# A change to a kernel

A Trainium2 kernel in Tile. Each change is traced through the code before it is run; then its result is given, and at the end why.

## The inputs

From the reference program:

~~~python
D_MODEL = 1024
BATCH = 1
SEQ = 512
DEPTH = 2
N_CONV_LAYERS = DEPTH // 2
N_ATTN_LAYERS = DEPTH - N_CONV_LAYERS
N_HEADS = 8
HEAD_DIM = D_MODEL // (2 * N_HEADS)
V_HEAD_DIM = 2 * HEAD_DIM
CONV_WIDTH = 31
FFN_CONV_WIDTH = 3
D_FF = ((8 * D_MODEL // 3 + 255) // 256) * 256
N_BUCKETS = 32
MAX_DISTANCE = 128
MAX_EXACT = N_BUCKETS // 2
Q_BLOCK = 128
EPS = 1e-6
DEPTH_2 = 1
A_HEADS = 8
A_HEAD_DIM = 64
A_WIDTH = A_HEADS * A_HEAD_DIM
IDX_HEADS = 4
IDX_DIM = 64
TOPK_MAX = 256
B_HEADS = 8
B_NOPE_DIM = 64
B_ROPE_DIM = 32
B_QK_DIM = B_NOPE_DIM + B_ROPE_DIM
B_V_DIM = 64
B_WIDTH = B_HEADS * B_V_DIM
Q_LORA = 256
KV_LORA = 128
ROPE_THETA = 10000.0
REL_BUCKETS = 32
REL_MAX_DIST = 128
N_BRANCHES = 2
D_FF_2 = 4 * D_MODEL
NEG_INF = -1e30
IN_SIZES = (A_WIDTH, A_HEAD_DIM, A_HEAD_DIM, IDX_HEADS * IDX_DIM, IDX_DIM, IDX_HEADS,
            Q_LORA, KV_LORA, B_ROPE_DIM, N_BRANCHES * D_MODEL)
D_IN = sum(IN_SIZES)
_drawn_inputs = setup_inputs
def setup_inputs(seed=0):
    out = dict(first_inputs(seed))
    for name, value in second_inputs(seed + 1).items():
        if name != "x":
            out[name + "_2"] = value
    return out
def setup_inputs(seed=0):
    import zlib
    import numpy as np
    out = dict(_drawn_inputs(seed))
    spreads = {}
    factors = {'cm_b1': 4.041,
     'cm_ln_b': 3.046,
     'lam': 3.021,
     'ffn_dwb': 3.052,
     'attn_norm_g_2': 7.311,
     'b_gate_2': 8.0,
     'q_latent_norm_g_2': 8.0,
     'kv_latent_norm_g_2': 8.0,
     'mlp_norm_g_2': 4.028,
     'final_norm_g_2': 2.769}
    for name, (base, spread) in spreads.items():
        noise = np.random.default_rng([zlib.crc32(name.encode()), seed]).standard_normal(out[name].shape)
        drawn = base * np.exp(spread * noise) if base else spread * noise
        out[name] = __import__('jax').numpy.asarray(drawn.astype(out[name].dtype))
    for name, factor in factors.items():
        out[name] = (out[name] * factor).astype(out[name].dtype)
    return out
~~~

## The kernel

This version passes the check below. Parts that the changes do not touch are left out, as marked.

~~~python
from contextlib import ExitStack
import itertools
import math
import concourse.bass as bass
import concourse.tile as tile
from concourse import mybir
from concourse._compat import with_exitstack
F32 = mybir.dt.float32
F32R = mybir.dt.float32r
BF16 = mybir.dt.bfloat16
I32 = mybir.dt.int32
AF = mybir.ActivationFunctionType
ALU = mybir.AluOpType
AX = mybir.AxisListType
PSUM = bass.MemoryType.PSUM
DRAM = bass.MemoryType.DRAM
S = 512
D = 1024
NT = 4
DFF = 2816
NF = DFF // 128
CW = 31
EPS = 1e-6
NEG = -1e30
SENT = -3.0e38
THR = [0, 1, 2, 3, 4, 5, 6, 7, 8, 9, 10, 11, 12, 13, 14, 15,
       16, 19, 21, 24, 27, 31, 35, 40, 46, 52, 59, 67, 77, 87, 99, 113]
LINIT = 0.8 - 0.6 * math.exp(-0.3 * 1)
PE_TAPS = [7, 3, 3, 7, 11, 19, 19, 22]
POOL_TAPS = [2, 3, 3, 1, 5, 0, 2, 2]
START_PAIRS = 3
START_POOL = False
START_GROUPS = [(0, 1), (1, 1), (2, 2), (4, 2), (6, 2)]
DELAY = 18
CONV_MOD = (2, 3, 5, 7)
FFN_MOD = ()
FFN_RATE = 2
INS = ['x', 'mod_w', 'mod_b', 'norm_g', 'cm_b2', 'lam', 'rel_bias', 'positions_2', 'rel_bias_2', 'final_norm_g_2']
class Pair:
    def __init__(self, his, los):
        self.his, self.los = his, los
    def hi(self, k, a=0, b=S):
        return self.his[k // 2][:, k % 2, a:b]
    def lo(self, k, a=0, b=S):
        return self.los[k // 2][:, k % 2, a:b]
class Builder:
    def __init__(self, ctx, tc, t):
        self.tc, self.nc, self.t = tc, tc.nc, t
        E = ctx.enter_context
        self.gp = E(tc.tile_pool(name="g", bufs=48))
        self.cp = E(tc.tile_pool(name="c", bufs=1))
        self.smp = E(tc.tile_pool(name="sm", bufs=24))
        self.pp = E(tc.tile_pool(name="ps", bufs=8, space=PSUM))
        self.dp = E(tc.tile_pool(name="dr", bufs=1, space=DRAM))
        self.uid = 0
        self.pieces = {}
        self.specs, self.aux, _ = piece_list()
        self.n_dma = self.n_split = self.n_got = 0
        self.la, self.ld = 3, 5
        self.bg = []
        self.late = []
        self.delay = DELAY
        self.bgrate = 0
        self.hi_dve = 0
        self.lo_pool = False
        self.branch = False
    def nm(self, p):
        self.uid += 1
        return f"{p}{self.uid}"
    def G(self, shape, dt=F32, n="g"):
        return self.gp.tile(shape, dt, tag="g", name=self.nm(n))
    def C(self, shape, dt=F32, n="c"):
        return self.cp.tile(shape, dt, tag=self.nm("ct"), name=self.nm(n))
    def SM(self, w, dt=F32, n="sm"):
        return self.smp.tile([128, w], dt, tag="sm", name=self.nm(n))
    def PS(self, shape=None, n="ps", dt=F32):
        return self.pp.tile(shape or [128, 512], dt, tag="ps", name=self.nm(n))
    def wap(self, off, shape):
        k, n = shape[1], shape[2]
        return self.t['w_all'][off:off + 128 * k * n].rearrange("(p k n) -> p k n", p=128, k=k)
    def _dma(self):
        i = self.n_dma
        key, shape, off = self.specs[i]
        raw = self.G(shape, n="wr")
        self.nc.sync.dma_start(out=raw, in_=self.wap(off, shape))
        self.pieces[i] = raw
        self.n_dma += 1
# ... lines 88 to 101 left out
    def ahead(self, n=None):
        while self.n_split < min(self.n_got + (self.la if n is None else n), len(self.specs)):
            self._split()
        while self.n_dma < min(self.n_got + self.ld, len(self.specs)):
            self._dma()
    def get(self, key):
        i = self.n_got
        assert self.specs[i][0] == key, (self.specs[i][0], key)
        self.n_got += 1
        self.ahead()
        self.tick()
        return self.pieces.pop(i)
    def tick(self, n=None):
        for _ in range(self.bgrate if n is None else n):
            if self.late and self.late[0][1] <= 0:
                try:
                    next(self.late[0][2])
                except StopIteration:
                    self.late.pop(0)
            for e in self.late:
                e[1] -= 1
            while self.bg:
                try:
                    next(self.bg[0][1])
                    break
                except StopIteration:
                    self.bg.pop(0)
    def finish(self, tag):
        while any(b[0] == tag for b in self.bg):
            t, g = self.bg.pop(0)
            for _ in g:
                pass
        while any(e[0] == tag for e in self.late):
            for _ in self.late.pop(0)[2]:
                pass
    def col(self, name):
        a, n = COLS[name]
        return self.colt[:, a:a + n]
    def rstd(self, ss, n, w=1):
        sd = self.SM(w)
        self.nc.scalar.activation(out=sd, in_=ss, func=AF.Sqrt, scale=1.0 / n, bias=self.eps)
        r = self.SM(w)
        self.nc.vector.reciprocal(out=r, in_=sd)
        return r
    def mm3(self, ps, lh, ll, rh, rl, start, stop):
        mm = self.nc.tensor.matmul
        mm(ps, lh, rh, start=start, stop=False)
        mm(ps, lh, rl, start=False, stop=False)
        mm(ps, ll, rh, start=False, stop=stop)
    def up_mm(self, ps, w, h, a=0, b=S, nk=8, m=128):
        wh, wl = w
        for k in range(nk):
            self.mm3(ps[:m, a:b], wh[:, k, :m], wl[:, k, :m], h.hi(k, a, b), h.lo(k, a, b), k == 0, k == nk - 1)
    def newpair(self, nk, n="h"):
        return Pair([self.G([128, 2, S], F32R, n=n + "h") for _ in range((nk + 1) // 2)],
                    [self.G([128, 2, S], F32R, n=n + "l") for _ in range((nk + 1) // 2)])
    def mac_pool(self, acc, src, s, first=False):
        nc, n = self.nc, src.shape[-1]
        p = acc if first else self.G([128, n], n="mp")
        nc.gpsimd.tensor_tensor(out=p, in0=src, in1=s.to_broadcast([128, n]), op=ALU.mult)
        if not first:
            nc.gpsimd.tensor_tensor(out=acc, in0=acc, in1=p, op=ALU.add)
    def mod_chunk(self, l, j, kind, g=None, act=None):
        nc, t = self.nc, self.t
        acc = self.G([128, 1024], n="macc")
        raws = []
        def load(k):
            r = self.G([128, 1024], n="mraw")
            nc.sync.dma_start(out=r, in_=t['mod_w'][l, k * 128:(k + 1) * 128, j * 1024:(j + 1) * 1024])
            raws.append(r)
        if kind == 'bc':
            nc.gpsimd.memset(acc, 0.0)
            nc.sync.dma_start(out=acc[0:1, :], in_=t['mod_b'][l:l + 1, j * 1024:(j + 1) * 1024])
        load(0)
        yield
        for k in range(8):
            if k + 1 < 8:
                load(k + 1)
            yield
            first = not k and kind == 'col'
            if k in (FFN_MOD if act is None else act):
                p = acc if first else self.G([128, 1024], n="mp")
                nc.scalar.activation(out=p, in_=raws[k], func=AF.Copy, scale=self.cact[:, k:k + 1])
                if not first:
                    nc.gpsimd.tensor_tensor(out=acc, in0=acc, in1=p, op=ALU.add)
            else:
                self.mac_pool(acc, raws[k], self.cact[:, k:k + 1], first)
            yield
        if kind == 'bc':
            gb = self.G([128, 1024], n="gbc")
            nc.sync.dma_start(out=gb, in_=g.partition_broadcast(128))
        self.late.append([f'm{l}{j}', self.delay, self.mod_end(l, j, kind, g, acc, gb if kind == 'bc' else None)])
    def mod_end(self, l, j, kind, g, acc, gb):
        nc = self.nc
        if kind == 'col':
            ps = self.PS([128, 8])
            for k in range(8):
                nc.tensor.matmul(ps[:, k:k + 1], acc[:, k * 128:(k + 1) * 128], self.ones[:, 0:1], start=True, stop=True)
            yield
            self.mod[l, j] = self.mod_fin(ps, l, j, g, 0, 8)
        else:
            for hf in range(2):
                ps = self.PS()
                nc.tensor.matmul(ps, self.ones, acc[:, hf * 512:hf * 512 + 512], start=True, stop=True)
                yield
                nc.vector.tensor_mul(gb[:, hf * 512:hf * 512 + 512], ps, gb[:, hf * 512:hf * 512 + 512])
            self.mod[l, j] = gb
        yield
    def mod_fin(self, ps, l, j, g, k0, n, o=None):
        nc = self.nc
        if o is None:
            o = self.C([128, 8], n="mcol")
        oo = o[:, k0:k0 + n]
        nc.vector.tensor_add(oo, ps, self.col(('mb', l, j))[:, k0:k0 + n])
        if g is not None:
            nc.vector.scalar_tensor_tensor(out=oo, in0=oo, scalar=1.0, in1=g[:, k0:k0 + n], op0=ALU.add, op1=ALU.mult)
        return o
    def sumsq(self, src, ss, n=1024):
        self.nc.scalar.activation(out=self.junk[:, :n], in_=src, func=AF.Square, accum_out=ss)
    def xr_of(self, tok, spill=True):
        nc = self.nc
        ss = self.SM(1)
        self.sumsq(self.x[tok], ss)
        r = self.rstd(ss, D)
        xr = self.G([128, 1024], n="xr")
        nc.vector.tensor_scalar(out=xr, in0=self.x[tok], scalar1=r, scalar2=None, op0=ALU.mult)
        if spill:
            nc.scalar.dma_start(out=self.xd[tok * 128:tok * 128 + 128, :], in_=self.x[tok])
        self.x[tok] = None
        self.xsrc[tok] = self.xd if spill else self.t['x'][0]
        return xr
    def reload(self):
        for tok in range(NT):
            if self.x[tok] is None:
                self.x[tok] = self.G([128, D], n="x")
                self.nc.scalar.dma_start(out=self.x[tok], in_=self.xsrc[tok][tok * 128:tok * 128 + 128, :])
    def transp(self, src, nb=8):
        out = []
        for q in range((nb + 3) // 4):
            ps = self.PS([128, 4, 128])
            for i in range(min(4, nb - 4 * q)):
                k = 4 * q + i
                self.nc.tensor.transpose(ps[:, i, :], src[:, k * 128:(k + 1) * 128], self.ident)
            out.append(ps)
        return out
    def evac_mod(self, ps, tok, h, A, sh):
        nc = self.nc
        hf = self.G([128, 8, 128], n="hf")
        for k in range(8):
            nc.scalar.activation(out=hf[:, k, :], in_=ps[k // 4][:, k % 4, :], func=AF.Identity,
                                 scale=A[:, k:k + 1], bias=sh[:, k:k + 1])
        self.put(hf, tok, h)
    def put(self, hf, tok, h):
        nc = self.nc
        s = slice(tok * 128, tok * 128 + 128)
        for q in range(4):
            nc.vector.tensor_copy(h.his[q][:, :, s], hf[:, 2 * q:2 * q + 2, :])
            nc.vector.tensor_sub(h.los[q][:, :, s], hf[:, 2 * q:2 * q + 2, :], h.his[q][:, :, s])
    def evac_gain(self, ps, tok, h, g):
        hf = self.G([128, 8, 128], n="hf")
        for k in range(8):
            gk = g[:, k:k + 1] if g.shape[1] > 1 else g[:, 0:1]
            self.nc.scalar.activation(out=hf[:, k, :], in_=ps[k // 4][:, k % 4, :], func=AF.Copy, scale=gk)
        self.put(hf, tok, h)
# ... lines 266 to 278 left out
    def down(self, act, nk, key, half0, chain, T, E, tail=4, bias=None, early=False, tokens=None):
        nc = self.nc
        pk = list(range(0, nk, 2))
        def mm(ps, tok, w, k0, n):
            a, b = tok * 128, tok * 128 + 128
            for i in range(n):
                k = k0 + i
                self.mm3(ps, act.hi(k, a, b), act.lo(k, a, b), w[0][:, i, :], w[1][:, i, :],
                         k == 0 and bias is None, k == nk - 1)
        def begin(ps, half):
            if bias is not None:
                for i, bt in enumerate(bias):
                    nc.tensor.matmul(ps, self.ones1r, bt[:, half * 512:half * 512 + 512], start=i == 0, stop=False)
        if early:
            self.reload()
        ps = [self.PS(n="acc") for _ in range(NT)]
# ... lines 295 to 319 left out
        ps = [self.PS(n="acc") for _ in range(NT)]
# ... lines 321 to 329 left out
        def part(tok, a, b):
            if not head and a == 0:
                begin(ps[tok], 1)
            for w, k0, n in ws[a:b]:
                mm(ps[tok], tok, w, k0, n)
# ... lines 335 to 349 left out
    def down8(self, act, key, chain, T, E, bias=None, pre=None):
# ... lines 351 to 355 left out
        for tok in range(NT):
# ... lines 357 to 361 left out
            for half in range(2):
                p = self.PS(n="acc")
                ps.append(p)
                if half and not tok:
                    ws += [self.get((key, 1, k0)) for k0 in range(0, 8, 2)]
                if bias is not None:
                    for i, bt in enumerate(bias):
                        nc.tensor.matmul(p, self.ones1r, bt[:, half * 512:half * 512 + 512], start=i == 0, stop=False)
                for k in range(8):
                    w = ws[half * 4 + k // 2]
# ... lines 372 to 384 left out
    def start_units(self, units, h, T, E, nA=4, first=2):
        ps = []
        for i in range(nA):
            key, m, post = units[i]
            w = self.get(key)
            p = self.PS(n="up")
            ps.append((w, p, m, post))
            self.up_mm(p, w, h, 0, 256, m=m)
            if i == 0 and first == 2:
# ... lines 394 to 402 left out
    def units(self, units, h):
        for key, m, post in units:
            w = self.get(key)
            p = self.PS(n="up")
            self.up_mm(p, w, h, m=m)
            post(p)
GATE_ORDER = [8, 9, 10, 11, 12, 13, 14, 15, 0, 1, 2, 3, 4, 5, 6, 7]
def piece_list():
    P, lay, aux = [], [], {}
    off = [0]
    def add(key, shape, fn):
        P.append((key, shape, off[0]))
        lay.append(fn)
        off[0] += shape[0] * shape[1] * shape[2]
    def up(key, w, cols, nk=8):
        def fn(i):
            v = w(i).reshape(nk, 128, -1).transpose(1, 0, 2)
            return [v[:, :, c0:c0 + n] for c0, n in cols]
        add(key, [128, nk, sum(n for _, n in cols)], fn)
    def down(key, w, nk):
        for half in range(2):
            for k0 in range(0, nk, 2):
                n = min(2, nk - k0)
                add((key, half, k0), [128, n, 512], lambda i, k0=k0, n=n, half=half: [
                    w(i)[k0 * 128:(k0 + n) * 128, half * 512:half * 512 + 512].reshape(n, 128, 512).transpose(1, 0, 2)])
    W = START_PAIRS * 128
# ... lines 429 to 435 left out
    def ffn(l):
        for j in range(NF):
            up(('fi', l, 'g', j), lambda i: i['ffn_w_in'][l], [(j * 128, 128)])
            up(('fi', l, 'v', j), lambda i: i['ffn_w_in'][l], [(DFF + j * 128, 128)])
        down(('fo', l), lambda i: i['ffn_w_out'][l], NF)
# ... lines 441 to 447 left out
    def wi(i):
        return i['w_in_2'][0]
# ... lines 450 to 456 left out
    def uq(i, a, e):
        return [i['w_uq_2'][0].reshape(2, 128, 8, 96)[:, :, :, a:e].transpose(1, 0, 2, 3).reshape(128, 2, 8 * (e - a))]
# ... lines 459 to 478 left out
    for k0, nk in START_GROUPS:
        for c in (1, 0):
            for r in range(nk):
                up(('m0', c, k0, r), lambda i, r=r, nk=nk: i['mod_w'][0, r * 512:r * 512 + 1024 // nk],
                   [(c * 1024 + k0 * 128, nk * 128)], nk=8 // nk)
    for key, shape, o in P[n:]:
        aux[key] = (o, shape)
    return P[:n], aux, lay
COL_VECS = [('c', 8, lambda i: i['c'][0]), ('n00', 8, lambda i: i['norm_g'][0, 0]),
# ... lines 488 to 490 left out
            ('taps', 8 * CW, lambda i: i['cm_dw'][0].reshape(-1)),
            ('n02', 8, lambda i: i['norm_g'][0, 2]), ('n10', 8, lambda i: i['norm_g'][1, 0]),
            ('n12', 8, lambda i: i['norm_g'][1, 2]), ('kvg', 8, lambda i: i['kv_norm_g']),
            (('mb', 0, 4), 8, lambda i: i['mod_b'][0, 4096:5120]), (('mb', 0, 3), 8, lambda i: i['mod_b'][0, 3072:4096]),
# ... lines 495 to 501 left out
COLS, NCOL = {}, 0
# ... lines 503 to 506 left out
def layout(inputs):
    import numpy as np
    P, aux, lay = piece_list()
    parts = []
    for fn in lay:
        v = fn(inputs)
        parts.append(np.ascontiguousarray(v[0] if len(v) == 1 else np.concatenate(v, axis=-1)).reshape(-1))
    d = {n: np.ascontiguousarray(inputs[n]) for n in INS}
    d['w_all'] = np.concatenate(parts)
    d['cols'] = np.ascontiguousarray(np.concatenate([f(inputs).reshape(n, 128).T for _, n, f in COL_VECS], axis=1))
    d.update(_consts())
    return d
# ... lines 519 to 521 left out
def tile_model(ctx, tc, t, out, stop=None):
    b = Builder(ctx, tc, t)
    with tc.manual_schedule():
        try:
            program(b, t, out, stop)
        except Stop:
            pass
def program(b, t, out, stop):
    nc = b.nc
    ng = t['norm_g']
    def dump():
        b.reload()
        for tok in range(NT):
            nc.sync.dma_start(out=out[0, tok * 128:tok * 128 + 128, :], in_=b.x[tok])
        raise Stop
    b.ident = b.C([128, 128], n="ident")
    b.colt = b.C([128, NCOL], n="cols")
    nc.sync.dma_start(out=b.colt[:, 0:NCOL0], in_=t['cols'][:, 0:NCOL0])
    nc.sync.dma_start(out=b.ident, in_=t['k_ident'])
    b.ones = b.C([128, 128], n="ones")
    nc.vector.memset(b.ones, 1.0)
# ... lines 543 to 547 left out
    b.xd = b.dp.tile([S, D], F32, name="xd")
    b.mod = {}
    b.cact = b.C([128, 8], n="cact")
    nc.scalar.activation(out=b.cact, in_=b.col('c'), func=AF.Silu)
    h = b.newpair(8)
    A0, sh0 = b.C([128, 8], n="mcol"), b.C([128, 8], n="mcol")
    raws, accs, group = {}, {}, {}
    for k0, nk in START_GROUPS:
        for i in range(nk):
            group[k0 + i] = (k0, nk)
    def m_load(k0, nk):
        for c in (1, 0):
            for r in range(nk):
                off, shape = b.aux['m0', c, k0, r]
                raws[c, k0, r] = b.G(shape, n="mraw")
                nc.sync.dma_start(out=raws[c, k0, r], in_=b.wap(off, shape))
    def m_acc(k0, nk):
        ac = accs[k0] = b.G([128, 2, nk * 128], n="macc")
        for k in range(8):
            for c in (1, 0):
                w = raws[c, k0, k // (8 // nk)][:, k % (8 // nk), :]
                if not c and START_POOL:
                    b.mac_pool(ac[:, 0, :], w, b.cact[:, k:k + 1], not k)
                elif not k:
                    nc.vector.tensor_scalar(out=ac[:, c, :], in0=w, scalar1=b.cact[:, 0:1], scalar2=None, op0=ALU.mult)
                else:
                    nc.vector.scalar_tensor_tensor(out=ac[:, c, :], in0=w, scalar=b.cact[:, k:k + 1], in1=ac[:, c, :],
                                                   op0=ALU.mult, op1=ALU.add)
            yield
    def m_fin(k0, nk):
        ps = b.PS([128, 2, nk])
        for c in (1, 0):
            for i in range(nk):
                nc.tensor.matmul(ps[:, c, i:i + 1], accs[k0][:, c, i * 128:i * 128 + 128], b.ones[:, 0:1],
                                 start=True, stop=True)
        b.mod_fin(ps[:, 1, :], 0, 1, b.col('n00'), k0, nk, A0)
        b.mod_fin(ps[:, 0, :], 0, 0, None, k0, nk, sh0)
    def h_t(k):
        ps = b.PS([128, 4, 128])
        for tok in range(NT):
            nc.tensor.transpose(ps[:, tok, :], xrs[tok][:, k * 128:k * 128 + 128], b.ident)
        return ps
    def h_evac(k, ps):
        p = ps.rearrange("p a c -> p (a c)")
        hf = b.G([128, 512], n="hf")
        nc.scalar.activation(out=h.hi(k), in_=p, func=AF.Identity, scale=A0[:, k:k + 1], bias=sh0[:, k:k + 1])
        nc.scalar.activation(out=hf, in_=p, func=AF.Identity, scale=A0[:, k:k + 1], bias=sh0[:, k:k + 1])
        nc.vector.tensor_sub(h.lo(k), hf, h.hi(k))
    cb1, cdwb, lng, lnb = b.col('b1'), b.col('dwb'), b.col('lng'), b.col('lnb')
    taps = b.col('taps')
    taph, tapl = b.C([128, 8 * CW], F32R, n="taph"), b.C([128, 8 * CW], F32R, n="tapl")
    dg = {}
    def diags(js):
        for j in js:
            dg[j] = []
            for k in range(PE_TAPS[j]):
                if k % 8 == 0:
                    dg[j].append((b.G([128, 8, 128], F32R, n="dh"), b.G([128, 8, 128], F32R, n="dl")))
                for tt, d in zip((taph, tapl), dg[j][k // 8]):
                    nc.scalar.activation(out=d[:, k % 8, :], in_=b.ident, func=AF.Copy,
                                         scale=tt[:, k * 8 + j:k * 8 + j + 1].bitcast(F32))
                if k % 2:
                    yield
            yield
# ... lines 612 to 615 left out
    for tok in range(NT):
        nc.sync.dma_start(out=b.x[tok], in_=t['x'][0, tok * 128:tok * 128 + 128, :])
    for _ in m_acc(*START_GROUPS[0]):
        pass
# ... lines 620 to 624 left out
    b._dma()
    nc.sync.dma_start(out=b.colt[:, NCOL0:], in_=t['cols'][:, NCOL0:])
    b.ahead(1)
    ex = diags([0, 1, 2, 3])
# ... lines 629 to 631 left out
    def steps(n):
        for _ in range(n):
            next(gemv, None)
    steps(8)
    b.ahead(2)
    acc = [b.PS(n="up") for _ in range(2 * START_PAIRS)]
    for k in range(8):
# ... lines 639 to 647 left out
        def mms(i0, i1):
            for i in range(i0, i1):
                b.mm3(acc[i], wh[:, 0, i * 128:i * 128 + 128], wl[:, 0, i * 128:i * 128 + 128], h.hi(k), h.lo(k),
                      k == 0, k == 7)
# ... lines 652 to 662 left out
        else:
            next(ex, None)
            next(ex, None)
        mms(n // 2, n)
    b.la, b.ld, b.lo_pool = 3, 5, False
    b2 = []
    brow = b.G([1, 1024], n="b2")
    nc.sync.dma_start(out=brow, in_=t['cm_b2'][0:1])
    for i in range(2):
        b2.append(b.G([1, 1024], F32R, n="b2s"))
    nc.vector.tensor_copy(b2[0], brow)
    nc.vector.tensor_sub(b2[1], brow, b2[0])
    z = [b.G([128, 2, S], n="z") for _ in range(4)]
    u, zp, pz = {}, {}, {}
    def glu(j, pa, pg):
        sg = b.G([128, 512], n="sg")
        nc.scalar.activation(out=sg, in_=pg, func=AF.Sigmoid, bias=cb1[:, 8 + j:9 + j])
        uf, uh, ul = b.G([128, CW - 1 + S], n="u"), b.G([128, CW - 1 + S], F32R, n="uh"), b.G([128, CW - 1 + S], F32R, n="ul")
        nc.vector.memset(uf[:, 0:CW - 1], 0.0)
        nc.vector.scalar_tensor_tensor(out=uf[:, CW - 1:], in0=pa, scalar=cb1[:, j:j + 1], in1=sg,
                                       op0=ALU.add, op1=ALU.mult)
        nc.scalar.copy(uh, uf)
        nc.vector.tensor_sub(ul, uf, uh)
        u[j] = (uf, uh, ul)
    def conv_pe(j):
        n = PE_TAPS[j]
        uf, uh, ul = u[j]
        zp[j] = b.PS(n="zp")
        for k in range(n):
            dh, dl = dg[j][k // 8]
            b.mm3(zp[j], dh[:, k % 8, :], dl[:, k % 8, :], uh[:, k:k + S], ul[:, k:k + S], k == 0, k == n - 1)
        dg.pop(j)
        k = CW - 1
        pz[j] = b.G([128, 512], n="pz")
        nc.scalar.activation(out=pz[j], in_=uf[:, k:k + S], func=AF.Identity, scale=taps[:, k * 8 + j:k * 8 + j + 1],
                             bias=cdwb[:, j:j + 1])
        k = CW - 2 - POOL_TAPS[j]
        nc.scalar.activation(out=z[j // 2][:, j % 2, :], in_=uf[:, k:k + S], func=AF.Copy, scale=taps[:, k * 8 + j:k * 8 + j + 1])
        for k in range(CW - 1 - POOL_TAPS[j], CW - 1):
            b.mac_pool(pz[j], uf[:, k:k + S], taps[:, k * 8 + j:k * 8 + j + 1])
    def conv_dve(j):
        uf = u[j][0]
        zz = z[j // 2][:, j % 2, :]
        pend = [zz, zp[j]]
        ks = list(range(PE_TAPS[j], CW - 2 - POOL_TAPS[j]))
        for i, k in enumerate(ks):
            a = pend[i % 2]
            nc.vector.scalar_tensor_tensor(out=a, in0=uf[:, k:k + S], scalar=taps[:, k * 8 + j:k * 8 + j + 1], in1=a,
                                           op0=ALU.mult, op1=ALU.add)
        nc.vector.tensor_add(zz, zz, zp.pop(j))
        nc.vector.tensor_add(zz, zz, pz.pop(j))
        u.pop(j)
    dgen = diags([4, 5, 6, 7])
    rb = rel_biases(b, t)
    b.bg = [(k, b.mod_chunk(*a, act=CONV_MOD)) for k, a in [
        ('m02', (0, 2, 'bc', ng[0, 1])), ('m04', (0, 4, 'col', b.col('n02'))), ('m03', (0, 3, 'col'))]]
    glu(0, acc[0], acc[START_PAIRS])
    for j in range(8):
        b.tick(3)
        next(rb, None)
        if START_PAIRS + j < 8:
            q = START_PAIRS + j
            pa, pg = b.PS(n="up"), b.PS(n="up")
            b.up_mm(pa, b.get(('w1', 'a', q)), h)
            if j == 0:
                for i in range(1, START_PAIRS):
                    glu(i, acc[i], acc[START_PAIRS + i])
                del acc
                for _ in ex:
                    pass
                conv_pe(0)
            b.up_mm(pg, b.get(('w1', 'g', q)), h)
        next(rb, None)
        for _ in range(6):
            next(dgen, None)
        b.tick(3)
        if j < 7:
            conv_pe(j + 1)
        conv_dve(j)
        b.tick(3)
        if START_PAIRS + j < 8:
            glu(q, pa, pg)
    b.lo_pool = True
    b.ahead(4)
    b.lo_pool = False
    b.branch = True
    for _ in rb:
        pass
    a_ = b.newpair(8)
    mv = b.C([128, NT, 2], n="mv")
    lsd, lrs, lnbias = b.SM(4), b.SM(4), b.SM(4)
    pst = {}
    for tok in range(NT):
        s = slice(tok * 128, tok * 128 + 128)
        pst[tok] = []
        st = b.SM(12)
        for q in range(2):
            p = b.PS([128, 4, 128])
            for i in range(4):
                k = 4 * q + i
                nc.tensor.transpose(p[:, i, :], z[k // 2][:, k % 2, s], b.ident)
            pst[tok].append(p)
            nc.vector.bn_stats(out=st[:, q * 6:q * 6 + 6], in_=p.rearrange("p a c -> p (a c)"))
        nc.vector.bn_aggr(out=mv[:, tok, :], in_=st.rearrange("p (a c) -> p a c", c=6))
        nc.scalar.activation(out=lsd[:, tok:tok + 1], in_=mv[:, tok, 1:2], func=AF.Sqrt, bias=b.eps)
    nc.vector.reciprocal(out=lrs, in_=lsd)
    zn = {}
    def ln_norm(tok):
        zn[tok] = b.G([128, 1024], n="zn")
        for q in range(2):
            nc.vector.tensor_scalar(out=zn[tok][:, q * 512:q * 512 + 512], in0=pst[tok][q].rearrange("p a c -> p (a c)"),
                                    scalar1=mv[:, tok, 0:1], scalar2=lrs[:, tok:tok + 1], op0=ALU.subtract, op1=ALU.mult)
        pst.pop(tok)
    def ln_put(tok):
        pb = b.transp(zn.pop(tok))
        hf = b.G([128, 8, 128], n="hf")
        for k in range(8):
            nc.scalar.activation(out=hf[:, k, :], in_=pb[k // 4][:, k % 4, :], func=AF.Silu,
                                 scale=lng[:, k:k + 1], bias=lnb[:, k:k + 1])
        b.put(hf, tok, a_)
    def ln_tok(tok):
        if tok == 0:
            ln_norm(0)
            ln_norm(1)
            ln_put(0)
            ln_norm(2)
            ln_put(1)
            ln_norm(3)
        elif tok < 3:
            ln_put(tok + 1)
        return True
    if stop == 'conf_in':
        dump()
    sk1, bias2 = b.rb
    y0 = {}
    def half0(tok, ps):
        if tok % 2 == 0:
            y0[-1] = b.G([128, 2, 512], n="y0")
        y0[tok] = y0[-1][:, tok % 2, :]
        nc.scalar.copy(y0[tok], ps)
    xr, tp = {}, {}
    def mk_chain(gb):
        def chain(tok, ps):
            b.post_norm(tok, y0.pop(tok), ps, gb())
            xr[tok] = b.xr_of(tok)
        return chain
    def chain8(gb):
        def chain(tok, ps0, ps1):
            b.post_norm(tok, ps0, ps1, gb())
            xr[tok] = b.xr_of(tok)
        return chain
    def T(tok):
        tp[tok] = b.transp(xr.pop(tok))
    def T_keep(tok):
        tp[tok] = b.transp(xr[tok])
    def ffn(l, fin):
        dw, dwb = b.col(('dw', l)), b.col(('dwb', l))
        inter = Pair([], [])
        pend = {}
        def conv3(ps, j):
            if j < NF:
                pend[-1] = b.G([128, 2, 512], n="fc")
            o = pend[-1][:, j // NF, :]
            nc.scalar.activation(out=o, in_=ps, func=AF.Identity, scale=dw[:, 88 + j:89 + j], bias=dwb[:, j:j + 1])
            nc.vector.scalar_tensor_tensor(out=o[:, 1:], in0=ps[:, :S - 1], scalar=dw[:, 44 + j:45 + j], in1=o[:, 1:],
                                           op0=ALU.mult, op1=ALU.add)
            nc.vector.scalar_tensor_tensor(out=o[:, 2:], in0=ps[:, :S - 2], scalar=dw[:, j:j + 1], in1=o[:, 2:],
                                           op0=ALU.mult, op1=ALU.add)
            return o
        def post_g(j):
            def f(ps):
                o = conv3(ps, j)
                nc.scalar.activation(out=o, in_=o, func=AF.Silu)
                pend[j] = o
            return f
        def post_v(j):
            def f(ps):
                o = conv3(ps, NF + j)
                g = pend.pop(j)
                nc.vector.tensor_mul(o, o, g)
                if j % 2 == 0:
                    inter.his.append(b.G([128, 2, S], F32R, n="ih"))
                    inter.los.append(b.G([128, 2, S], F32R, n="il"))
                nc.scalar.copy(inter.hi(j), o)
                nc.vector.tensor_sub(inter.lo(j), o, inter.hi(j))
            return f
        units = []
        for j in range(NF):
            units.append((('fi', l, 'g', j), 128, post_g(j)))
            units.append((('fi', l, 'v', j), 128, post_v(j)))
        return units, inter
    def run_ffn(l, E, h, bg, rate, chain, T2, E2):
        units, inter = ffn(l, None)
        b.bg += bg
        b.bgrate = rate
        b.start_units(units, h, T, E, first=3)
        b.down(inter, NF, ('fo', l), half0, chain, T2, E2)
    b.finish('m02')
    b.bgrate = FFN_RATE
    h = b.newpair(8)
    def E_mod(h, l, ja, js):
        def E(tok):
            if tok == 0:
                b.finish(f'm{l}{ja}')
                b.finish(f'm{l}{js}')
            b.evac_mod(tp.pop(tok), tok, h, b.mod[l, ja], b.mod[l, js])
        return E
    E = E_mod(h, 0, 4, 3)
    b.reload()
    for _ in b.down8(a_, 'w2', chain8(lambda: b.mod[0, 2]), T, E, bias=b2, pre=ln_tok):
        pass
    if stop == 'conf':
        dump()
    def lam_gen():
        lamt = b.G([128, 256], n="lamt")
        nc.sync.dma_start(out=lamt, in_=t['lam'][0].rearrange("a d -> (a d)").partition_broadcast(128))
        yield
        yield
# ... lines 881 to 890 left out
        yield
    mods = [('lam', lam_gen()), ('m05', b.mod_chunk(0, 5, 'bc', ng[0, 3])), ('m12', b.mod_chunk(1, 2, 'bc', ng[1, 1])),
            ('m11', b.mod_chunk(1, 1, 'col', b.col('n10'))), ('m10', b.mod_chunk(1, 0, 'col')),
            ('m14', b.mod_chunk(1, 4, 'col', b.col('n12'))), ('m13', b.mod_chunk(1, 3, 'col')),
            ('m15', b.mod_chunk(1, 5, 'bc', ng[1, 3]))]
    holder = {}
    def E_kv(tok):
        if tok == 0:
            holder['kv'] = b.newpair(8)
        b.evac_gain(tp.pop(tok), tok, holder['kv'], b.col('kvg'))
    run_ffn(0, E, h, mods, FFN_RATE, mk_chain(lambda: b.mod[0, 5]), T_keep, E_kv)
    if stop == 'ffn0':
        dump()
# ... lines 904 to 912 left out
        for tok in range(NT):
# ... lines 914 to 931 left out
    for q in range(2):
        bts = b.G([128, 4, 256], n="bt")
        a0 = sk1[4 * q:4 * q + 1, 0, 127:128]
        nc.sync.dma_start(out=bts, in_=bass.AP(a0.tensor, a0.offset, [[383, 128], [128 * 384, 4], [1, 256]]))
        for i in range(4):
            bt[4 * q + i] = bts[:, i, :]
# ... lines 938 to 952 left out
    def attn1_s(hd, qb):
# ... lines 954 to 956 left out
        for c in range(2):
            p = b.PS(n="sc")
            nc.tensor.matmul(p[:, :n], qt[hd][c * 64:c * 64 + 64, qb * 128:qb * 128 + 128],
                             kt[hd][c * 64:c * 64 + 64, :n], start=True, stop=True)
            sc.append(p)
        m = b.SM(4)
        nm = b.SM(2)
# ... lines 964 to 991 left out
    def attn1_t(hd, qb, pt):
        p = b.PS([128, 4, 128], n="aT")
        for kb in range(qb + 1):
            nc.tensor.transpose(p[:, kb, :], pt[:, 0, kb * 128:kb * 128 + 128], b.ident)
        at = b.G([128, 4, 128], n="at")
        nc.scalar.copy(at[:, :qb + 1, :], p[:, :qb + 1, :])
        return at
    def attn1_v(hd, qb, at, ri):
        p = b.PS([128, 128], n="pv")
        for kb in range(qb + 1):
            nc.tensor.matmul(p, at[:, kb, :], v[kb][:, hd * 128:hd * 128 + 128], start=kb == 0, stop=kb == qb)
        oo = o[qb][:, hd * 128:hd * 128 + 128]
        nc.scalar.activation(out=oo, in_=p, func=AF.Copy, scale=ri[:, 0:1])
        nc.scalar.activation(out=b.junk[:, 0:128], in_=p, func=AF.Square, scale=ri[:, 0:1], accum_out=oss[qb][:, hd:hd + 1])
# ... lines 1006 to 1021 left out
    for _ in proj(0):
# ... lines 1023 to 1025 left out
    sg = b.C([128, 1], n="sg")
    nc.vector.tensor_scalar(out=sg, in0=b.col('subln'), scalar1=1.0 - LINIT, scalar2=None, op0=ALU.mult)
    age = {}
    h = b.newpair(8)
    E = E_mod(h, 1, 4, 3)
    def done(j):
        hd, tok = todo[j]
        if hd < 7:
            return
        if tok == 0:
            holder['oc'] = b.newpair(8)
            b.reload()
            fillers.append(b.down8(holder['oc'], 'wo', chain8(lambda: b.mod[1, 2]), T, E, pre=lambda tok: age.get(tok, 0) >= 12))
        r = b.rstd(oss[tok], 128, w=8)
        nc.vector.tensor_tensor(out=o[tok].rearrange("p (h e) -> p h e", e=128),
# ... lines 1041 to 1043 left out
    def advance():
        for tok in age:
            age[tok] += 1
            if age[tok] == 6:
                b.evac_gain(b.transp(o[tok]), tok, holder['oc'], sg)
        while fillers:
            try:
                next(fillers[0])
                return
            except StopIteration:
                fillers.pop(0)
    fillers = [proj(hd) for hd in range(1, 8)]
    def fill(i, part):
        n = (112 * (2 * i + part + 1)) // 52 - (112 * (2 * i + part)) // 52 if i < 26 else 4
        for _ in range(n):
            advance()
# ... lines 1060 to 1062 left out
    if stop == 'attn':
        dump()
    ang2, mlg, bgt, qlg, kvl = [b.col(n) for n in ('ang', 'mlg', 'bgt', 'qlg', 'kvl')]
    def E_b2(tok):
        if tok == 0:
            holder['h2'] = b.newpair(8)
        b.evac_gain(tp.pop(tok), tok, holder['h2'], ang2)
# ... lines 1070 to 1073 left out
def second(b, t, out, stop, T, tp, xr, holder, E_b2, bias2, pipeline, bgt, qlg, kvl, mlg, dump, half0):
# ... lines 1075 to 1080 left out
    SWAP = [(j + 16) % 32 for j in range(32)]
    def G2(n):
        g = b.G([128, 2, 512], n=n)
        return [g[:, 0, :], g[:, 1, :]]
# ... lines 1085 to 1090 left out
    def p_ikak(ps):
        nc.scalar.copy(ikt[0:64, :], ps[0:64, :])
        nc.vector.tensor_copy(ikt[64:128, :], ps[0:64, :])
        nc.scalar.copy(akt[0:64, :], ps[64:128, :])
        nc.vector.tensor_copy(akt[64:128, :], ps[64:128, :])
    def p_mix(ps):
        nc.scalar.copy(mix[0:100, :], ps[0:100, :])
        sw = b.G([128, 512], n="sw")
        nc.vector.stream_shuffle(sw[64:96, :], mix[64:96, :], SWAP)
        nc.vector.tensor_mul(krope[64:96, :], mix[64:96, :], cos_t[64:96, :])
        nc.vector.tensor_mul(sw[64:96, :], sw[64:96, :], sin_t[64:96, :])
        nc.vector.tensor_add(krope[64:96, :], krope[64:96, :], sw[64:96, :])
    def cp(dst, scale=1.0):
        def f(ps):
            nc.scalar.activation(out=dst, in_=ps, func=AF.Copy, scale=scale)
        return f
# ... lines 1107 to 1111 left out
    def latent(src, g, n, dst):
# ... lines 1113 to 1119 left out
        R = b.G([128, 512], n="R")
# ... lines 1121 to 1141 left out
    ps = b.PS([128, NT, 128])
    for tok in range(NT):
# ... lines 1144 to 1156 left out
        for tok in range(NT):
# ... lines 1158 to 1163 left out
    def qn_up():
        wh, wl = b.get('uqn')
        for j in range(4):
            p = b.PS(n="uq")
            for k in range(2):
                b.mm3(p, wh[:, k, j * 128:j * 128 + 128], wl[:, k, j * 128:j * 128 + 128], cn.hi(k), cn.lo(k), k == 0, k == 1)
            nc.scalar.copy(qh[j][0:64, 0, :], p[0:64, :])
            nc.vector.tensor_copy(qh[j][0:64, 1, :], p[64:128, :])
            yield
# ... lines 1173 to 1188 left out
    def unit_gen(key, act, post, nk=8):
        w = b.get(key)
        p = b.PS(n="unit")
        for k in range(nk):
            b.mm3(p, w[0][:, k, :], w[1][:, k, :], act.hi(k), act.lo(k), k == 0, k == nk - 1)
            if k < nk - 1:
                yield
        post(p)
        yield
    def alternate(x, y, n):
        for _ in x:
            for _ in range(n):
                next(y, None)
        for _ in y:
            pass
# ... lines 1204 to 1244 left out
    SCB = 96 ** -0.5
# ... lines 1246 to 1290 left out
    def att_t(hd, qb, pt2):
        p = b.PS([128, 4, 128], n="aT")
        for kb in range(qb + 1):
            nc.tensor.transpose(p[:, kb, :], pt2[:, 0, kb * 128:kb * 128 + 128], b.ident)
        at = pt2[:, 1, :].rearrange("p (a c) -> p a c", c=128)
        nc.vector.tensor_copy(at[:, :qb + 1, :], p[:, :qb + 1, :])
        return at
    def mk_v(val, od):
        def f(hd, qb, at, ri):
            p = b.PS([128, 64], n="pv")
            for kb in range(qb + 1):
                nc.tensor.matmul(p, at[:, kb, :], val(kb, hd), start=kb == 0, stop=kb == qb)
            nc.scalar.activation(out=od[qb][:, hd * 64:hd * 64 + 64], in_=p, func=AF.Copy, scale=ri)
        return f
    hb = b.C([128, 16], n="hb")
    nc.vector.tensor_scalar(out=hb, in0=bgt, scalar1=0.5, scalar2=None, op0=ALU.mult)
    def gate(j):
        def f(ps):
            if j % 2 == 0:
                gates[j // 2] = b.G([128, 2, 512], n="gate")
            nc.scalar.activation(out=gates[j // 2][:, j % 2, :], in_=ps, func=AF.Tanh, scale=0.5, bias=hb[:, j:j + 1])
        return f
    def branch_b(j):
        def f(ps):
            g = gates[4 + j // 2][:, j % 2, :]
            nc.vector.scalar_tensor_tensor(out=g, in0=g, scalar=1.0, in1=ps, op0=ALU.add, op1=ALU.mult)
        return f
# ... lines 1318 to 1323 left out
    def cmaj(tok, src, dst):
        ps = b.transp(src[tok], 4)[0]
        a = slice(tok * 128, tok * 128 + 128)
        hf = b.G([128, 4, 128], n="hf")
        nc.scalar.copy(hf, ps)
        for q in range(2):
            nc.vector.tensor_copy(dst.his[q][:, :, a], hf[:, 2 * q:2 * q + 2, :])
            nc.vector.tensor_sub(dst.los[q][:, :, a], hf[:, 2 * q:2 * q + 2, :], dst.his[q][:, :, a])
    def advance():
        for kt in age:
            age[kt] += 1
            if age[kt] == 3:
                cmaj(kt[1], ob if kt[0] == 'm' else oa, yb if kt[0] == 'm' else ya[0])
        while fillers:
            try:
                next(fillers[0])
                return
            except StopIteration:
                fillers.pop(0)
    def s_of(kind, hd, qb):
        if kind == 'd' and not oa:
            oa.extend(G2("oa") + G2("oa"))
        if kind == 'd' and qb and qb not in msk:
            while qb not in msk:
                b.tick(1)
        return (mla_s if kind == 'm' else dsa_s)(hd, qb)
    def v_of(kind, hd, qb, at, ri):
        vals[kind](hd, qb, at, ri)
    def done(j):
        kind, hd, qb = todo[j]
        if hd == 7:
            if kind == 'd' and not ya:
                ya.append(b.newpair(4, n="ya"))
            age[kind, qb] = 0
    plan = [3.4] * 32 + [1.6] * 40
    owed = [0.0]
    def fill(i, part):
        owed[0] += plan[i] / 2
        while owed[0] >= 1:
            owed[0] -= 1
            advance()
        b.tick(1)
# ... lines 1366 to 1378 left out
    def half_add(tok, ps):
        nc.vector.tensor_add(b.x[tok][:, 0:512], b.x[tok][:, 0:512], ps)
    def chain3(tok, ps0, ps1):
        half_add(tok, ps0)
        nc.vector.tensor_add(b.x[tok][:, 512:], b.x[tok][:, 512:], ps1)
        xr[tok] = b.xr_of(tok)
    def E3(tok):
        if tok == 0:
            holder['h3'] = b.newpair(8)
        b.evac_gain(tp.pop(tok), tok, holder['h3'], mlg)
    b.reload()
    for _ in b.down8(mg, 'wout', chain3, T, E3):
# ... lines 1391 to 1397 left out
        def mk(j):
            def f(ps):
                r = b.G([128, 512], n="r")
                nc.scalar.activation(out=r, in_=ps, func=AF.Relu)
                nc.vector.scalar_tensor_tensor(out=r, in0=ps, scalar=0.0, in1=r, op0=ALU.max, op1=ALU.mult)
                if j % 2 == 0:
                    inter.his.append(b.G([128, 2, S], F32R, n="ih"))
                    inter.los.append(b.G([128, 2, S], F32R, n="il"))
                nc.scalar.copy(inter.hi(j), r)
                nc.vector.tensor_sub(inter.lo(j), r, inter.hi(j))
            return f
        return [(('f1', q * 16 + j), 128, mk(j)) for j in range(16)]
    def none(*a):
        pass
    def add1(tok, ps):
        nc.vector.tensor_add(b.x[tok][:, 512:], b.x[tok][:, 512:], ps)
    def final(tok, ps):
        add1(tok, ps)
        ss = b.SM(1)
        b.sumsq(b.x[tok], ss)
        r = b.rstd(ss, D)
        y = b.G([128, 1024], n="y")
        nc.vector.scalar_tensor_tensor(out=y, in0=b.x[tok], scalar=r, in1=fg, op0=ALU.mult, op1=ALU.mult)
        nc.sync.dma_start(out=out[0, tok * 128:tok * 128 + 128, :], in_=y)
# ... lines 1422 to 1427 left out
def rope_tables(b, t):
# ... lines 1429 to 1440 left out
    MAGIC = 12582912.0
# ... lines 1442 to 1464 left out
def rel_biases(b, t):
# ... lines 1466 to 1490 left out
    ps = b.PS()
# ... lines 1492 to 1495 left out
    fd1 = b.dp.tile([8, 384], F32, name="fd1")
    nc.sync.dma_start(out=fd1, in_=f1)
    yield
    sk1 = b.dp.tile([8, 128, 384], F32, name="sk1")
# ... lines 1500 to 1503 left out
    ps = b.PS()
# ... lines 1505 to 1508 left out
    fd2 = b.dp.tile([8, 1024], F32, name="fd2")
    nc.sync.dma_start(out=fd2, in_=f2)
    yield
    sk2 = b.dp.tile([8, 128, 640], F32, name="sk2")
    nc.sync.dma_start(out=sk2, in_=fd2[:, 0:640].unsqueeze(1).to_broadcast([8, 128, 640]))
    yield
    bias2 = b.dp.tile([8, S, S], F32, name="bias2")
# ... lines 1516 to 1535 left out
        ps = b.PS([128, 1])
# ... lines 1537 to 1557 left out
def _consts():
    import numpy as np
    d = np.arange(511, -1, -1)
    bucket = np.searchsorted(np.array(THR), d, side='right') - 1
    oh2 = (bucket[None, :] == np.arange(32)[:, None]).astype(np.float32)
    oh1 = oh2[:, 256:].copy()
    oh1[31] -= 1.0
    invf = np.float32(10000.0) ** (-np.arange(0, 32, 2, dtype=np.float32) / np.float32(32))
    p = np.arange(128)
    rope = np.stack([invf[p % 16], np.where(p % 32 < 16, -1.0, 1.0)], 1).astype(np.float32)
    return {'k_ident': np.eye(128, dtype=np.float32), 'k_onehot': np.concatenate([oh1, oh2], 1),
            'k_rope': np.ascontiguousarray(rope)}
def build(nc, arrays, stop=None):
    t = {}
    for name, a in arrays.items():
        t[name] = nc.dram_tensor(f"in_{name}_dram", a.shape, mybir.dt.from_np(a.dtype), kind="ExternalInput").ap()
    out = nc.dram_tensor("out_0_dram", (1, 512, 1024), F32, kind="ExternalOutput").ap()
    with tile.TileContext(nc) as tc:
        tile_model(tc, t, out, stop)
def kernel(**inputs):
    import numpy as np
    import concourse.bacc as bacc
    from concourse.bass_utils import run_bass_kernel_spmd
    nc = bacc.Bacc("TRN2", target_bir_lowering=False, num_devices=1)
    arrays = layout(inputs)
    build(nc, arrays)
    r = run_bass_kernel_spmd(nc, [{f"in_{n}_dram": a for n, a in arrays.items()}], core_ids=[0])
    return r.results[0]["out_0_dram"]
~~~

## The check

Each version is built for the chip and then run in the instruction-level simulator with its race detector on. The run must end, and the outputs must be finite and agree with the reference within bounds. A version can fail by a data race, a semaphore race, a deadlock, NaN or inf, wrong values, a read of memory that it has not written, or a refusal by the build. The simulator fills memory that was never written with NaN and refuses most reads of bytes that still belong to an earlier tile. Tile gives a tile its slot at its first write; tiles of one tag take their slots in the order in which the code first writes them, while other ready work may be reordered; a deadlock over slots is found when the kernel is built. The race detector takes semaphore waits and drains, with what follows from them, as order. Queue order serves between TensorE's matmuls and transposes, except in the row-tile case below; on another engine it does not order a compute instruction's write after an earlier compute instruction's read, whatever the distance. It also counts as data races, when nothing orders them, two engines on one PSUM bank and 32-partition quadrant, reads included; two matmuls from different row tiles of one tiling mode into one bank and quadrant; and two Pool instructions in which different Q7 cores both read or both write the same 16 partitions, the cores being counted from each operand's start partition. A wait on an engine's compute instruction covers its earlier compute instructions. Most reads of SBUF or PSUM bytes last written under another tensor's name are refused, padding included.

## Change 1, to the kernel above

~~~diff
--- before.py
+++ after.py
@@ -27,7 +27,7 @@
        16, 19, 21, 24, 27, 31, 35, 40, 46, 52, 59, 67, 77, 87, 99, 113]
 LINIT = 0.8 - 0.6 * math.exp(-0.3 * 1)
 PE_TAPS = [7, 3, 3, 7, 11, 19, 19, 22]
-POOL_TAPS = [2, 3, 3, 1, 5, 0, 2, 2]
+POOL_TAPS = [3, 4, 4, 2, 6, 2, 3, 3]
 START_PAIRS = 3
 START_POOL = False
 START_GROUPS = [(0, 1), (1, 1), (2, 2), (4, 2), (6, 2)]
@@ -35,6 +35,7 @@
 CONV_MOD = (2, 3, 5, 7)
 FFN_MOD = ()
 FFN_RATE = 2
+PM = (1, 0)
 INS = ['x', 'mod_w', 'mod_b', 'norm_g', 'cm_b2', 'lam', 'rel_bias', 'positions_2', 'rel_bias_2', 'final_norm_g_2']
 class Pair:
     def __init__(self, his, los):
@@ -191,6 +192,20 @@
             gb = self.G([128, 1024], n="gbc")
             nc.sync.dma_start(out=gb, in_=g.partition_broadcast(128))
         self.late.append([f'm{l}{j}', self.delay, self.mod_end(l, j, kind, g, acc, gb if kind == 'bc' else None)])
+    def mod_pe(self, l, j, g=None):
+        nc = self.nc
+        raws = []
+        for k in range(8):
+            raws.append(self.G([128, 1024], n="mraw"))
+            nc.sync.dma_start(out=raws[k], in_=self.t['mod_w'][l, k * 128:(k + 1) * 128, j * 1024:(j + 1) * 1024])
+        yield
+        ps = self.PS([128, 8])
+        for i in range(8):
+            for k in range(8):
+                nc.tensor.matmul(ps[:, i:i + 1], raws[k][:, i * 128:i * 128 + 128], self.cact[:, k:k + 1],
+                                 start=k == 0, stop=k == 7)
+            yield
+        self.mod[l, j] = self.mod_fin(ps, l, j, g, 0, 8)
     def mod_end(self, l, j, kind, g, acc, gb):
         nc = self.nc
         if kind == 'col':
@@ -715,7 +730,7 @@
     dgen = diags([4, 5, 6, 7])
     rb = rel_biases(b, t)
     b.bg = [(k, b.mod_chunk(*a, act=CONV_MOD)) for k, a in [
-        ('m02', (0, 2, 'bc', ng[0, 1])), ('m04', (0, 4, 'col', b.col('n02'))), ('m03', (0, 3, 'col'))]]
+        ('m02', (0, 2, 'bc', ng[0, 1])), ('m04', (0, 4, 'col', b.col('n02')))]]
     glu(0, acc[0], acc[START_PAIRS])
     for j in range(8):
         b.tick(3)
@@ -748,6 +763,11 @@
     b.branch = True
     for _ in rb:
         pass
+    pm = b.mod_pe(0, 3)
+    def pmod(n):
+        for _ in range(n):
+            next(pm, None)
+    pmod(1 + PM[0])
     a_ = b.newpair(8)
     mv = b.C([128, NT, 2], n="mv")
     lsd, lrs, lnbias = b.SM(4), b.SM(4), b.SM(4)
@@ -762,6 +782,7 @@
                 k = 4 * q + i
                 nc.tensor.transpose(p[:, i, :], z[k // 2][:, k % 2, s], b.ident)
             pst[tok].append(p)
+            pmod(PM[1])
             nc.vector.bn_stats(out=st[:, q * 6:q * 6 + 6], in_=p.rearrange("p a c -> p (a c)"))
         nc.vector.bn_aggr(out=mv[:, tok, :], in_=st.rearrange("p (a c) -> p a c", c=6))
         nc.scalar.activation(out=lsd[:, tok:tok + 1], in_=mv[:, tok, 1:2], func=AF.Sqrt, bias=b.eps)
@@ -784,6 +805,7 @@
         if tok == 0:
             ln_norm(0)
             ln_norm(1)
+            pmod(9)
             ln_put(0)
             ln_norm(2)
             ln_put(1)
~~~

### Trace

1. Diff, hunk by hunk.
 - `POOL_TAPS` becomes `[3, 4, 4, 2, 6, 2, 3, 3]`. It sets the split of the 31 conv taps over ScalarE, VectorE and Pool, and how many `mp` tiles (tag "g") are used.
 - `PM = (1, 0)` is a new step plan.
 - `mod_pe` is a new generator: eight `mraw` tiles (tag "g"), one `[128, 8]` PSUM tile (tag "ps", one bank), 64 matmuls with one moving column each, then `mod_fin`.
 - `m03` leaves `b.bg`.
 - `pm = b.mod_pe(0, 3)` and `pmod(1 + PM[0])` go ahead of the LayerNorm statistics.
 - `pmod(PM[1])` goes inside the statistics loop.
 - `pmod(9)` goes in `ln_tok(0)`, between `ln_norm(1)` and `ln_put(0)`.

2. Taps. Does each of the 31 taps still occur once? For j=0: PE 0..6; `ks = range(7, 26)` is 7..25; `k = CW - 2 - POOL_TAPS[j]` = 26 on ScalarE; Pool 27..29; tap 30 into `pz`. For j=4: PE 0..10, VectorE 11..22, ScalarE 23, Pool 24..29, tap 30. For j=5: PE 0..18, VectorE 19..26, ScalarE 27, Pool 28..29, tap 30. For j=7: PE 0..21, VectorE 22..25, ScalarE 26, Pool 27..29, tap 30. Every tap occurs once. Columns read by tap k are k..k+511, at most 541 of the 542 in `u`.

3. Pool operands. `mac_pool(pz[j], ...)` works on `[128, 512]` SBUF tiles starting at partition 0, so each core stays on its own 16 partitions. `pz[j]` is written first by the ScalarE activation with `AF.Identity`. The extra trips repeat the same pair of instructions on tracked tiles, and Tile supplies their semaphores.

4. Who now makes `b.mod[0, 3]`? `E_mod(h, 0, 4, 3)` reads it after `b.finish('m03')`, which finds no entry and returns. `mod_pe` yields once after the loads and eight times in the i loop, so the tenth `next` runs `mod_fin`. Calls made: 2, then 8 × 0, then 9, which is 11 in all. The tenth falls in `pmod(9)`, and the eleventh meets the default `None`. The value is set before `ln_put(0)`, hence before any E. `('mb', 0, 3)` is in `COL_VECS`. This closes.

5. Matmul values. `raws[k][:, i*128:i*128+128]` is stationary `[128, 128]`, and `self.cact[:, k:k + 1]` is moving `[128, 1]`; the output is `ps[:, i:i + 1]`. The sum over k of W_k^T c_k is the wanted product, and both operands are F32. Group i starts only after group i-1 has ended (`start=k == 0, stop=k == 7`). By the Trainium skill's page on PSUM, `first_mm` clears bits over the whole bank but leaves data, so finished columns 0..i-1 keep their sums. No group is open when another starts, and no value is lost.

6. Background order. `b.tick(3)` occurs three times in each of 8 trips, so 72 ticks. A chunk takes 18 `next` calls. `m02` enters `late` at tick 18 and `m04` at tick 36; with `DELAY = 18` they run from ticks 37 and 55 and end inside the conv loop. No half-run `mod_end` therefore holds a bank when the statistics begin. Removing `m03`, whose end was due only after tick 72, leaves that unchanged.

7. Banks in the statistics phase. The pool is `tile_pool(name="ps", bufs=8, space=PSUM)`, and every `PS` shares tag "ps". The first `next` of `pm` only issues loads. The second runs `ps = self.PS([128, 8])` and the eight matmuls of i=0. That is its first write, so it takes a slot: 1 of 8. Its last accessor is `mod_fin`, reached only at the tenth call, inside `pmod(9)`.

8. Loop by hand, with `pmod(0)` doing nothing. tok 0: `p` for q=0 and q=1, held 3. tok 1: held 5. tok 2: held 7. tok 3, q=0: held 8. tok 3, q=1: a ninth live tile is first written by `nc.tensor.transpose(p[:, i, :], ...)`, with no free slot. Each `p` is kept in `pst[tok]` and read later by `ln_norm(tok)`, so `bn_stats` does not end its life.

9. Can one of the `pst` banks come free first? `ln_norm(0)` reads `lrs[:, 0:1]`, written by `nc.vector.reciprocal(out=lrs, in_=lsd)` over all four columns. Column 3 of `lsd` comes from `mv[:, 3, 1:2]`, from `bn_aggr` of tok 3, from `bn_stats` of tok 3 q=1, from the ninth tile itself. That is a data cycle, so none of the seven earlier `pst` tiles can go first, nor can the eighth.

10. Can the `mod_pe` bank come free first? It needs the matmuls of i=1..7 and `mod_fin`. These do not depend on the ninth tile's data, so no data cycle runs through them. They are written after it, though: TensorE gets tok 3 q=1's transposes first, then `pmod(9)`. The kernel is traced under `with tc.manual_schedule():`, and its hand-set ticks and `DELAY` rely on the written order. In that order TensorE stands at the transposes waiting for a slot, while the release waits for matmuls queued behind them. A scheduler that hoisted the i=1..7 matmuls and `mod_fin` as ready work would escape, since their tile already has its slot. Only that freedom separates this from a certain deadlock.

11. Was the old version at the limit? Without `mod_pe`, the statistics need exactly 4 × 2 = 8 banks, equal to `bufs=8`. `ln_norm(0)` and `ln_norm(1)` then free four before `ln_put(0)` asks for two. The new early bank is the only excess.

12. Tag "g". Eight `mraw` tiles of 4 KiB last until `pmod(9)`, while `a_` (8 tiles) is first written only in `ln_put(0)`. `z` holds 4. `_split`, `down8` and `rel_biases` are partly or wholly left out, so the exact count of the 48 slots cannot be formed; the printed lines show no overflow.

13. Weighing. The taps, the values and the hand-over of `b.mod[0, 3]` hold. The fault is the ninth live PSUM tile: one bank taken by `pmod(2)` and released only in `pmod(9)`, around a loop that needs all eight. The build is expected to report a deadlock over "ps" slots at tok 3, q=1. The doubt left is whether ready matmuls may be moved ahead under the manual schedule.

Verdict before the run: it deadlocks (chance of passing: 14 in 100).

### Result

The version deadlocked.

~~~text
DeadlockException: Deadlock detected!
Tile ps389_3327 (needed by I-3328, InstMatmult from kernel.py::783) is waiting for a slot of tag 'ps' of pool 'ps' (bufs=8); all of that tag's slots are held by ps364_3254, ps379_3276, ps380_3282, ps382_3291, ps383_3297, ps385_3306, ps386_3312, ps388_3321.
If the tiles on a line above must be live at the same time, raise bufs= for their tag or give some of them another tag.
  line 1605, in kernel: build(nc, arrays)
  line 1597, in build: with tile.TileContext(nc) as tc:
~~~

## Trying a fix

Step 8 found it. `ps389_3327` is the tile of tok 3, q=1; `ps364_3254` is the `mod_pe` bank that `PM[0] = 1` opens early, and the other seven holders are the earlier statistics tiles. The bank must open only in `pmod(9)`, after `ln_norm(1)`.

~~~diff
--- before.py
+++ after.py
@@ -36,5 +36,5 @@
 FFN_MOD = ()
 FFN_RATE = 2
-PM = (1, 0)
+PM = (0, 0)
 INS = ['x', 'mod_w', 'mod_b', 'norm_g', 'cm_b2', 'lam', 'rel_bias', 'positions_2', 'rel_bias_2', 'final_norm_g_2']
 class Pair:
~~~

`pmod(1)` now only issues the loads, so the statistics hold eight banks. `ln_norm(0)` and `ln_norm(1)` release four; `pmod(9)` then takes one, and its nine calls are eight groups and `mod_fin`, which frees it before `ln_put(0)`. `b.mod[0, 3]` is still set in time. The eight `mraw` tiles are held as long as before; left-out lines near `down8` and a hidden later fault are the remaining risk. Chance of passing: 87 in 100.

The patched version passed the check.

The pass confirms that the late start of `mod_pe` leaves the statistics their eight banks and that tag "g" still fits; the patched version was not run on a chip. It cures the fault. It gives up the group i=0 before the statistics. "The bank must open only in `pmod(9)`" is too strong: by the printed lines, `PM = (9, 0)` would run `mod_fin` before the loop; no run tested that.

## Why change 1 failed

The rule comes from the check and the message: a slot is held from a tile's first write until its last use, and first writes of one tag follow the written order. Before the change, the bank of `m03`'s `mod_end` was opened and read within the ticks of the conv loop, ahead of the statistics, which then had all of `bufs=8`.

On a chip. The build stops while the instructions are being ordered, so no program exists and nothing reaches a chip.

The trace in hindsight. The forecast was right. Steps 7 to 10 decided it.

Step 6 is false in three numbers. `tick` pops an ended chunk and starts the next one in the same tick, so `m04` enters `late` at tick 35, not "at tick 36", and runs from 54, not 55. `m03`'s end was not "due only after tick 72"; by the printed lines it began at tick 71, and its `mod_fin` ran at tick 72. Nothing in the verdict rests on these.

The open doubt of step 10, whether ready i=1..7 matmuls might be hoisted under `manual_schedule`, is settled: they did not rescue the build. Step 12 rested on left-out lines; the patched version, which holds its eight `mraw` tiles until the same `pmod(9)`, shows that its "g" tiles fit.

To carry over. When a generator that holds a PSUM tile is interleaved with a phase that fills every slot of the same tag, count the `next` calls up to the tile's last reader. Check that this reader is written before the phase asks for its last slot, or that the tile is first written only after the phase has given slots back. Also check whether the phase's own tiles can be freed before that request.
